# A change to a kernel

A Trainium2 kernel in raw Bass. Each change is traced through the code before it is run; then its result is given, and at the end why.

## The inputs

From the reference program:

~~~python
D_MODEL = 2048
BATCH = 1
SEQ = 256
DEPTH = 1
GRID_W = 64
CTX_LEN = 256
Q_BLOCK = 128
HEAD_DIM = 128
BRANCH_W = 512
N_BRANCHES = 4
MIX_W = N_BRANCHES * BRANCH_W
A_HEADS = 4
A_KV_HEADS = 2
B_HEADS = 4
NA_KH = 8
NA_KW = 16
C_HEADS = 4
C_KV_HEADS = 2
WINDOW = 128
D_HEADS = 4
MLA_KV_RANK = 512
MLA_NOPE = 128
MLA_ROPE = 64
MLA_V = 128
MLA_QK = MLA_NOPE + MLA_ROPE
ROPE_THETA = 10000.0
EPS = 1e-6
IN_SPLITS = (
    A_HEADS * HEAD_DIM, A_KV_HEADS * HEAD_DIM, A_KV_HEADS * HEAD_DIM, BRANCH_W,
    B_HEADS * HEAD_DIM, B_HEADS * HEAD_DIM, B_HEADS * HEAD_DIM, BRANCH_W,
    C_HEADS * HEAD_DIM, C_KV_HEADS * HEAD_DIM, C_KV_HEADS * HEAD_DIM, BRANCH_W,
    D_HEADS * MLA_QK, MLA_KV_RANK, MLA_ROPE, BRANCH_W,
)
IN_COLS = sum(IN_SPLITS)
PLE_DIM = 256
SSM_HEAD_DIM = 64
SSM_INNER = D_MODEL
SSM_HEADS = SSM_INNER // SSM_HEAD_DIM
SSM_GROUPS = 4
SSM_STATE = 128
SSM_CONV = 4
SSM_CHUNK = 128
SSM_HPG = SSM_HEADS // SSM_GROUPS
ATT_HEAD_DIM = 64
FFN_CONV = 3
def setup_inputs(seed=0):
    out = dict(first_inputs(seed))
    for name, value in second_inputs(seed + 1).items():
        if name != "x":
            out[name + "_2"] = value
    return out
def setup_inputs(seed=0):
    import zlib
    import numpy as np
    out = dict(_drawn_inputs(seed))
    spreads = {}
    factors = {'ctx': 3.539,
     'norm_g': 8.0,
     'b_ada': 8.0,
     'a_q_g': 8.0,
     'a_k_g': 8.0,
     'b_q_g': 8.0,
     'b_k_g': 8.0,
     'b_rpb': 8.0,
     'c_q_g': 8.0,
     'c_k_g': 8.0,
     'c_sink': 8.0,
     'd_q_g': 8.0,
     'd_k_g': 8.0,
     'd_kv_g': 8.0,
     'd_w_uk': 6.962,
     'attn_norm_g_2': 3.142,
     'conv_b_2': 28.072,
     'd_skip_2': 200.0,
     'ssm_norm_g_2': 37.776,
     'q_norm_g_2': 67.683,
     'k_norm_g_2': 8.0,
     'sinks_2': 200.0,
     'ffn_norm_g_2': 13.317,
     'ffn_conv_b_2': 13.267,
     'ple_norm_g_2': 200.0,
     'ple_post_g_2': 200.0}
    for name, (base, spread) in spreads.items():
        noise = np.random.default_rng([zlib.crc32(name.encode()), seed]).standard_normal(out[name].shape)
        drawn = base * np.exp(spread * noise) if base else spread * noise
        out[name] = __import__('jax').numpy.asarray(drawn.astype(out[name].dtype))
    for name, factor in factors.items():
        out[name] = (out[name] * factor).astype(out[name].dtype)
    return out
~~~

## The kernel

This version passes the check below. Parts that the changes do not touch are left out, as marked.

~~~python
from contextlib import ExitStack
import numpy as np
import concourse.bass as bass
from concourse import mybir
F32 = mybir.dt.float32
FR = mybir.dt.float32r
I32 = mybir.dt.int32
ALU = mybir.AluOpType
ACT = mybir.ActivationFunctionType
AX = mybir.AxisListType.X
P = 128
D = 2048
NT = 2
# ... lines 14 to 24 left out
JOBS1 = [(512, 512, 4, 0), (0, 512, 2, None), (1024, 512, 2, None),
# ... lines 26 to 28 left out
PCW = 2624
JOBS2 = ([(5152, 512, "T"), (5120, 32, "N")] + [(c, 512, "T") for c in range(5664, 8224, 512)]
         + [(c, 512, "F") for c in range(2048, 5120, 512)] + [(c, 512, "T") for c in range(0, 2048, 512)])
# ... lines 32 to 34 left out
def shape_constants():
# ... lines 36 to 46 left out
    for off, n in ((K_ROPEH, 64), (K_ROPER, 32)):
        f = n // 2
        inv = (np.float32(10000.0) ** (-np.arange(f, dtype=np.float32) / np.float32(f))).astype(np.float32)
        for t in range(NT):
# ... lines 51 to 53 left out
            c[:, off + 2 * n * t:off + 2 * n * t + n] = np.cos(ang)
            c[:, off + 2 * n * t + n:off + 2 * n * (t + 1)] = np.sin(ang)
# ... lines 56 to 77 left out
def build(nc, a, out):
    ctx = ExitStack()
    with ctx:
# ... lines 81 to 89 left out
        XH, XL = XHL[:, 0, :], XHL[:, 1, :]
        TMP = at("tmp", 51032, [P, 2, 512])
# ... lines 92 to 107 left out
        PX = at("px", 35840, [P, NT, IN1])
        PC = at("pc", 20480, [P, NT, PCW])
        RPB = [PX[0:64, h // 2, 2560 + 896 * (h % 2):3456 + 896 * (h % 2)].rearrange("p (r c) -> p r c", r=7)
               for h in range(4)]
        SQ = at("sq1", 49792, [P, 1024])
        RT = at("rope_tmp", 25728, [P, 4, 384])
# ... lines 114 to 124 left out
        RTAB = at("rope_tab", 51800, [P, 256])
# ... lines 126 to 134 left out
        Z = at("z", 12288, [P, NT, D])
# ... lines 136 to 173 left out
        PXH, PXL = at("p_hi", 49152, [P, 512], FR), at("p_lo", 49664, [P, 512], FR)
# ... lines 175 to 177 left out
        bank = [ctx.enter_context(nc.psum_tensor(f"bank{i}", [P, 512], F32)) for i in range(8)]
# ... lines 179 to 200 left out
        evac = sem("evac")
# ... lines 202 to 209 left out
        sc_done = sem("scores_done")
# ... lines 211 to 219 left out
        ht_copied = sem("heads_t_copied")
# ... lines 221 to 261 left out
        N_IN1, J_IN1 = 0, 8
        N_KV, J_KV = N_IN1 + 15 * 8, J_IN1 + 15
        N_O1, J_O1 = N_KV + 4, J_KV + 2
# ... lines 265 to 273 left out
        def banks_of(j):
            return bank[0:4] if j % 2 == 0 else bank[4:8]
# ... lines 276 to 283 left out
        def kv_banks(j):
            return banks_of(j + 1)
# ... lines 286 to 305 left out
        def tiles_of(phase):
            if phase == "in1":
                return [[(a["w_in"], 256 * g, 2, c, w) for g in range(8)] for c, w, _, _ in JOBS1]
            if phase == "kv":
                return [[(a[x], 256 * g, 2, 0, 512) for g in range(2)] for x in ("d_w_uk", "d_w_uv")]
            if phase == "o1":
                return [[(a["w_out"], 256 * g, 2, c, 512) for g in range(8)] for c in range(0, D, 512)]
            if phase == "in2":
                return [[(a["w_in_2"], 0, 16, c, w)] if w == 32 else
                        [(a["w_in_2"], 256 * g, 2, c, w) for g in range(8)] for c, w, _ in JOBS2]
            if phase == "o2":
                return [[(a["w_out_2"], 256 * g, 2, c, 512) for g in range(16)] for c in range(0, D, 512)]
            if phase == "dn":
                return [[(a["w_down_2"], 256 * g, 2, c, 512) for g in range(22)] for c in range(0, D, 512)]
            if phase == "pp":
                return [[(a["w_ple_proj_2"], 0, 2, c, 512)] for c in range(0, D, 512)]
            if phase == "pg":
# ... lines 323 to 327 left out
        for n, (jj, g) in enumerate(IN1_ORDER):
            TILES.append(floats(IN1_T[jj][g]))
            if g == 7:
                LAST[n] = J_IN1 + jj
        for first, jobs in ((N_KV, KV_T), (N_O1, O1_T),
# ... lines 333 to 335 left out
            for job in jobs:
                TILES.extend(floats(t) for t in job)
                LAST[len(TILES) - 1] = J_IN1 + len(LAST)
        assert N_END == len(TILES)
        QKV_JOBS = {1: "A", 4: "B", 8: "C"}
        GATE_JOBS = {2: "A", 6: "B", 9: "C"}
# ... lines 342 to 346 left out
        KVH = {"A": 2, "B": 4, "C": 2, "D": 4}
        COL = {"A": A0, "B": B0, "C": C0, "D": D0}
        PCC = {"A": 0, "B": 512, "C": 1536, "D": 2048}
        OCOL = {"A": 0, "B": 512, "C": 1024, "D": 1536}
        GCOL = {"A": 1024, "B": 3072, "C": 4608, "D": DG}
        SSQ = {"A": 48, "B": 96, "C": 136, "D": 72}
# ... lines 353 to 356 left out
        def kd(tt):
            return PX[:, tt % 2, 768 * (tt // 2):768 * (tt // 2) + 768].rearrange("p (h d) -> p h d", h=4)
        def vd(tt):
            return PX[:, tt, CKV:CKV + 512] if tt < 2 else PC[:, tt - 2, 2048:2560]
        def value1(m, h, blk):
# ... lines 362 to 364 left out
            if blk < 2:
                return PC[:, blk, PCC[m] + KVH[m] * P + j * P:PCC[m] + KVH[m] * P + (j + 1) * P]
            c = COL[m] + 512 + KVH[m] * P + j * P
            return PX[:, blk - 2, c:c + P]
        def key_rows(m, j, blk, lo, n):
            if m == "D":
                return kd((blk + 2) % 4)[:, j, lo:lo + n]
            if blk < 2:
                return PC[:, blk, PCC[m] + j * P + lo:PCC[m] + j * P + lo + n]
            c = COL[m] + 512 + j * P + lo
            return PX[:, blk - 2, c:c + n]
        def query_rows(m, h, t, lo, n):
            hd = 192 if m == "D" else P
            c = COL[m] + h * hd + lo
            return PX[:, t, c:c + n]
        QTS = {"A": QT, "B": QT, "C": QTR, "D": QTD}
# ... lines 381 to 385 left out
        def key_group(m, j, lo, n, dst):
            return [key_rows(m, j, blk, lo, n) for blk in range(4)], dst
# ... lines 388 to 430 left out
        ROUNDS = {
# ... lines 432 to 434 left out
            R_KV: [([PX[:, t, CKV + k * P:CKV + (k + 1) * P] for t in range(NT)]
                    + [PC[:, t, 2048 + k * P:2048 + (k + 1) * P] for t in range(NT)],
# ... lines 437 to 445 left out
        def _(sp):
            def load(n, dst, src, slot, first=False):
                if not first:
                    sp.wait_ge(lo_ready, n - (RING - 1))
                sp.dma_start(dst, src).then_inc(w_in[slot], 16)
# ... lines 451 to 474 left out
            for n in range(6, N_KV):
# ... lines 476 to 479 left out
            for first, jobs in ((N_KV, KV_T), (N_O1, O1_T), (N_IN2, IN2_T), (N_O2, O2_T), (N_PP, PP_T)):
# ... lines 481 to 502 left out
        def _(g):
# ... lines 504 to 509 left out
            def roots(col, n, size, ready=None):
# ... lines 511 to 516 left out
                own(nc.gpsimd.tensor_scalar(s, s, 1.0 / size, EPS, ALU.mult, ALU.add))
# ... lines 518 to 521 left out
            def roots_h():
# ... lines 523 to 525 left out
                own(nc.gpsimd.tensor_tensor(v[:, :, 0:2], v[:, :, 0:2], v[:, :, 2:4], ALU.add))
                s = ST[:, 40:42]
                own(nc.gpsimd.tensor_tensor(s.rearrange("p (t j) -> p t j", j=1), v[:, :, 0:1], v[:, :, 1:2], ALU.add))
                own(nc.gpsimd.tensor_scalar(s, s, 1.0 / D, EPS, ALU.mult, ALU.add))
# ... lines 530 to 539 left out
            own(nc.gpsimd.tensor_scalar(ST[:, 32:34], ST[:, 32:34], 1.0 / D, EPS, ALU.mult, ALU.add))
# ... lines 541 to 547 left out
            g.dma_start(RTAB[:, :], a["const"][:, K_ROPEH:K_ROPEH + 256]).then_inc(s_tabh, 16)
            own(nc.gpsimd.memset(PX[0:64, :, 2560:4352], 0.0))
# ... lines 550 to 552 left out
            g.dma_start(rpb_dram.rearrange("p (t c) -> p t c", t=NT), PX[0:64, :, 2560:4352]).then_inc(s_rpb, 16)
            roots(SSQ["A"], 16, P)
            roots(SSQ["B"], 24, P)
# ... lines 556 to 565 left out
            own(nc.gpsimd.tensor_scalar(dq, dq, 1.0 / 192, EPS, ALU.mult, ALU.add))
            nc.gpsimd.tensor_tensor(dq, dq, half[:, 0:8], ALU.pow).then_inc(s_dqr, 1)
            roots(36, 4, 512)
            g.wait_ge(tile_used, N_KV)
# ... lines 570 to 613 left out
        def _(act):
# ... lines 615 to 623 left out
            def copy(dst, src):
                return nc.scalar.activation(dst, src, ACT.Copy)
            def phase(first, end, copy_out, later=None, moving=None, begin=None):
                for n in range(begin or first + 2, end + 2):
                    if moving is not None and n - 2 - first < len(ROUNDS[moving]):
                        one_round(moving, n - 2 - first)
                    split(n)
                    if n - 2 in LAST:
                        act.wait_ge(tile_used, n - 1)
                        copy_out(LAST[n - 2])
                    for back in range(3, 14):
                        if later and n - back in LAST and n - back >= first:
                            later(LAST[n - back], back)
# ... lines 637 to 639 left out
            def one_round(first, k):
                r, (_, pieces, place) = first + k, ROUNDS[first][k]
                act.wait_ge(tr, r + 1)
                if pieces[0][3] is not None and r % 2 == 1:
                    if r >= 2:
                        act.wait_ge(xl_ready, r - 1)
                    for c0, c1, scale, shift in pieces:
                        ins = nc.scalar.activation(TMP[:, 1, c0:c1], round_bank(r)[:, c0:c1], ACT.Identity, scale=scale,
                                                   bias=shift)
                    own(ins)
                    copy(XH[:, place:place + 512], TMP[:, 1, :]).then_inc(xh_ready, 1)
                    return
                for c0, c1, scale, shift in pieces:
                    dst, src = (PXH if first == R_PP else XH)[:, place + c0:place + c1], round_bank(r)[:, c0:c1]
                    if scale is None:
                        ins = copy(dst, src)
                    elif shift is None:
                        ins = nc.scalar.activation(dst, src, ACT.Copy, scale=scale)
                    else:
                        ins = nc.scalar.activation(dst, src, ACT.Identity, scale=scale, bias=shift)
# ... lines 660 to 669 stand in the diff
                        if t == 0 or k < 3:
                            own(ins)
                    if k == 3:
                        ins.then_inc(sums, 1)
                return f
            def groups(first, todo, b0=6):
                for k, (src, dst) in enumerate(todo, first):
                    act.wait_ge(ht, k + 1)
                    n = dst.shape[0]
                    b = bank[b0 + k % 2][0:n, :]
                    if len(dst.shape) == 3:
                        b = b.rearrange("p (a c) -> p a c", a=dst.shape[1])
                    copy(dst, b).then_inc(ht_copied, 1)
            def prob(u, s_of, width, nh, sink, buf):
                act.wait_ge(nm_ready, u + 1)
                if u >= 2:
                    act.wait_ge(pt_done, u - 1)
                for i in range(nh):
                    ins = nc.scalar.activation(buf[:, u % 2, i * width:(i + 1) * width],
                                               score_bank(u)[:, i * width:(i + 1) * width], ACT.Exp,
# ... lines 690 to 739 left out
            split(8)
            def out_in1(j):
                c, w, nt, pc = JOBS1[j - J_IN1]
                if j == J_IN1:
                    act.wait_ge(s_modc, 4)
                if j == J_IN1 + 5:
                    act.wait_ge(s_rpb, 16)
                if j == J_IN1 + 10:
                    act.wait_ge(s_gcols, 1)
                for tt in range(nt):
                    dst = PX[:, tt, c:c + w] if tt < NT else PC[:, tt - NT, pc:pc + w]
                    ins = copy(dst, banks_of(j)[tt][:, 0:w])
                ins.then_inc(evac, 1)
            def gate_exp(m, k):
                act.wait_ge(sums, k)
                nc.scalar.activation(SQ[:, :].rearrange("p (t n) -> p t n", t=NT),
                                     PX[:, :, GCOL[m]:GCOL[m] + 512], ACT.Tanh, scale=0.5).then_inc(se_exp, 1)
            def later_in1(j, back):
                m = GATE_JOBS.get(j - J_IN1)
# ... lines 759 to 765 stand in the diff
            def attend1(first, end, begun=False):
                if not begun:
                    prob1(first)
                for u in range(first, end):
                    if u + 1 < end:
                        prob1(u + 1)
                    copy_pt(u, PT)
                    if 2 <= u <= 5:
                        one_round(R_KV, u - 2)
                    if u == 6:
                        gate_exp("D", 5)
                    for k in GROUPS_AT.get(u, ()):
                        groups(k, GROUPS1[k:k + 1])
            groups(0, GROUPS1[0:4])
            attend1(0, 8)
            def out_kv(j):
                if j == J_KV:
                    act.wait_ge(o_done, 8)
                    for tt in range(4):
                        ins = copy(kd(tt)[:, :, 0:P], kv_banks(j)[tt][:, :].rearrange("p (h d) -> p h d", h=4))
                else:
                    for tt in range(2, 4):
                        ins = copy(vd(tt), kv_banks(j)[tt][:, :])
                ins.then_inc(evac, 1)
            def later_kv(j, back):
                if j == J_KV and back == 3:
                    groups(4, GROUPS1[4:10], 2)
            phase(N_KV, N_O1 - 1, out_kv, later_kv)
# ... lines 794 to 796 left out
            out_kv(J_KV + 1)
# ... lines 798 to 807 left out
            phase(N_O1, N_IN2, gate_rows, later_o1, R_O1)
            job_squares(J_O1, JUNK)(J_O1 + 3, 3)
            def out_in2(j):
                c, w, kind = JOBS2[j - J_IN2]
                b = banks_of(j)
                if j == J_IN2:
                    act.wait_ge(rstd, 7)
                if kind == "N":
                    copy(DTF[0:32, :], b[0][0:32, 0:256]).then_inc(dt_rows, 1)
                    return
                if kind == "F":
# ... lines 819 to 822 left out
                for t in range(NT):
                    if c < 2048:
                        dst = Z[:, t, c:c + w]
                    elif c < 7200:
                        dst = Q2[:, t, c - 5152:c - 5152 + w]
                    else:
                        dst = KV2[:, t, c - 7200:c - 7200 + w]
                    ins = nc.scalar.activation(dst, b[t][:, 0:w], ACT.Copy, scale=ST[:, 40 + t:41 + t])
                ins.then_inc(evac, 1)
            def later_in2(j, back):
                c, w, kind = JOBS2[j - J_IN2]
                if w == 32 and back == 3:
                    act.wait_ge(dt_t, 1)
                    for t in range(NT):
                        ins = nc.scalar.activation(DTR[:, t, :], banks_of(j)[1][:, 32 * t:32 * t + 32], ACT.Copy,
# ... lines 838 to 843 left out
                    act.wait_ge(s_dt_v, 1)
                    own(nc.scalar.activation(DT_E, DT_T, ACT.Exp))
                    nc.scalar.activation(DT_EA, S2[:, 32:64], ACT.Exp)
                    nc.scalar.activation(DT_L, DT_E, ACT.Ln, bias=1.0).then_inc(s_dt_a, 1)
                if w == 32 and back == 6:
                    act.wait_ge(s_ang, 1)
                    nc.scalar.activation(SIN, ANG, ACT.Sin)
                    nc.scalar.activation(COS, ANG2, ACT.Sin).then_inc(s_sin, 1)
                if c < 2048 and back == 3:
                    act.wait_ge(evac, j + 1)
                    if c:
                        act.wait_ge(z_done, c // W)
                    nc.scalar.activation(ZE[:, :, :], Z[:, :, c:c + W], ACT.Tanh, scale=0.5).then_inc(se_exp, 1)
                if kind == "F" and back == 5:
                    q = (c - 2048) // W
                    act.wait_ge(xb_ready, q + 1)
                    if q >= 2:
                        act.wait_ge(cv_used, q - 1)
                    for i in range(4):
                        k = 4 * q + i
# ... lines 864 to 870 stand in the diff
            for n in range(N_IN2 + 2, N_IN2 + 5):
                split(n)
            one_round(R_IN2, 6)
            one_round(R_IN2, 7)
            def decay(b):
                act.wait_ge(seg_ps, b + 1)
                if b >= 3:
                    act.wait_ge(y_mm, b - 2)
                nc.scalar.activation(m_ring(b), bank[b % 4][:, :].rearrange("p (h l) -> p h l", h=4),
                                     ACT.Exp).then_inc(seg_e, 1)
            def states_step(i):
                if i == 5:
                    act.wait_ge(s_dt_v, 3)
                    nc.scalar.activation(DEC, DL, ACT.Exp)
                    nc.scalar.activation(E1, CS[:, 32:64], ACT.Exp).then_inc(s_dt_a, 1)
                if i == 6:
                    act.wait_ge(s_hs, 16)
                if 6 <= i < 15:
                    groups(HT_XS + i - 6, XS_GROUPS[i - 6:i - 5])
                if i in (22, 23):
# ... lines 891 to 896 left out
            phase(N_IN2, NZ, out_in2, later_in2, begin=N_IN2 + 5)
            for n in range(NZ + 2, N_O2 + 2):
                phase(N_IN2, n - 1, out_in2, later_in2, begin=n)
# ... lines 900 to 966 left out
            phase(N_O2, N_PP, lambda j: None, later_o2, R_O2)
# ... lines 968 to 978 left out
            GB, UB = banks_of(J_UP), banks_of(J_UP + 1)
# ... lines 980 to 1021 left out
            phase(N_DN + 2, N_PG, lambda j: None, later_dn, begin=N_DN + 9)
# ... lines 1023 to 1036 left out
            def out_pg(j):
                if j > J_PG:
                    act.wait_ge(evac, j)
                for t in range(NT):
                    ins = nc.scalar.activation(SG[:, t, :], banks_of(j)[t][:, :], ACT.Tanh, scale=ST[:, 42 + t:43 + t])
                ins.then_inc(se_exp, 1)
            phase(N_PG, N_END, out_pg, begin=N_PG + 7)
        @block.vector
        def _(dve):
            own = Chain(dve, v_own)
            tt_, ts_, stt = nc.vector.tensor_tensor, nc.vector.tensor_scalar, nc.vector.scalar_tensor_tensor
            def lo(n, slot, size):
                dve.wait_ge(hi_ready, n + 1)
                tt_(wlo[:, slot, 0:size], raw[:, slot, 0:size], whi[:, slot, 0:size].bitcast(F32),
                    ALU.subtract).then_inc(lo_ready, 1)
# ... lines 1052 to 1054 left out
            def phase(first, end, copy_out=None, later=None, moving=None, begin=None):
                for n in range(begin or first + 2, end + 2):
                    if moving is not None and (moving in (R_O1, R_O2)) <= n - 2 - first < len(ROUNDS[moving]):
                        one_round(moving, n - 2 - first)
                    split(n)
                    for gate_no in GATE_AT.get(n - 1, ()):
                        gate_tile(gate_no)
                    if n == N_IN1 + 77:
                        gate_columns()
                    if copy_out and n - 2 in LAST:
                        dve.wait_ge(tile_used, n - 1)
                        copy_out(LAST[n - 2])
                    for back in range(3, 14):
                        if later and n - back in LAST and n - back >= first:
                            later(LAST[n - back], back)
# ... lines 1070 to 1072 left out
            def one_round(first, k):
                r, (_, pieces, place) = first + k, ROUNDS[first][k]
                dve.wait_ge(xh_ready, r + 1)
                if pieces[0][3] is not None and r % 2 == 0:
                    if r >= 2:
                        dve.wait_ge(xl_ready, r - 1)
                    for c0, c1, scale, shift in pieces:
                        ins = ts_(TMP[:, r % 2, c0:c1], round_bank(r)[:, c0:c1], scale, shift, ALU.mult, ALU.add)
                    own(ins)
                if pieces[0][3] is not None:
                    tt_(XL[:, place:place + 512], TMP[:, r % 2, :], XH[:, place:place + 512].bitcast(F32),
                        ALU.subtract).then_inc(xl_ready, 1)
                    return
                xh, xl = (PXH, PXL) if first == R_PP else (XH, XL)
                for c0, c1, scale, _ in pieces:
                    lo_, hi_ = xl[:, place + c0:place + c1], xh[:, place + c0:place + c1].bitcast(F32)
                    src = round_bank(r)[:, c0:c1]
                    if scale is None:
                        ins = tt_(lo_, src, hi_, ALU.subtract)
                    else:
                        ins = stt(lo_, src, scale, hi_, ALU.mult, ALU.subtract)
                ins.then_inc(xl_ready, 1)
            def silu_from_tanh(t, x):
                own(stt(t, t, 1.0, x, ALU.add, ALU.mult))
                return ts_(x, t, 0.5, None, ALU.mult)
            def heads3(ap, nh):
                return ap.rearrange("p (h d) -> p h d", h=nh)
            def per_head(col, nh, hd):
                return ST[:, col:col + nh].rearrange("p (h d) -> p h d", d=1).to_broadcast([P, nh, hd])
            def over_heads(ap, nh):
                return ap.rearrange("p (h d) -> p h d", h=1).to_broadcast([P, nh, ap.shape[1]])
            def squares(src, col, scratch):
                nh, hd = src.shape[1], src.shape[2]
                q = heads3(scratch[:, 0:nh * hd], nh)
                own(tt_(q, src, src, ALU.mult))
                own(nc.vector.tensor_reduce(ST[:, col:col + nh], q, AX, ALU.add))
            def scale_heads(src, col, gains):
                h = 0
                for n, gain in gains:
                    for k in range(h, h + n):
# ... lines 1113 to 1129 stand in the diff
            nc.vector.tensor_copy(CT.rearrange("p (k w) -> p w k", w=2),
                                  bank[4][:, 0:32].rearrange("p (w k) -> p w k", w=2))
            dve.wait_ge(s_ones, 1)
            nc.vector.tensor_copy(CT32[:, :, 0:2].rearrange("p k w -> p w k"),
                                  bank[4][:, 0:32].rearrange("p (w k) -> p w k", w=2)).then_inc(s_ctc, 1)
            dve.wait_ge(s_xrs, 1)
            for t in range(NT):
                ts_(H0N[:, t, :], H0N[:, t, :], ST[:, 32 + t:33 + t], None, ALU.mult)
            dve.wait_ge(rstd, 1)
            for t in range(NT):
                ins = ts_(CX[:, t, :], CX[:, t, :], ST[:, 34 + t:35 + t], None, ALU.mult)
            ins.then_inc(xn_ready, 1)
            dve.wait_ge(s_colp, 1)
            nc.vector.tensor_copy(COLS[:, 0:124], bank[5][:, 0:124])
            ts_(COLS[:, 128:224], bank[5][:, 128:224], 0.5, None, ALU.mult)
            own(nc.vector.tensor_copy(COLS[:, 224:256], bank[5][:, 224:256]))
            own(ts_(COLS[:, 80:104], COLS[:, 80:104], 0.5, None, ALU.mult))
            dve.sem_inc(s_cols, 1)
            def mod_columns(i):
                dve.wait_ge(s_modc, i + 1)
# ... lines 1150 to 1153 left out
                own(tt_(sb, b[:, 0], pair(MCOL_B[:, 16 + 4 * i:20 + 4 * i]), ALU.add))
                tt_(bb, b[:, 1], pair(MCOL_B[:, 4 * i:4 * i + 4]), ALU.add)
                own(stt(sb, sb, 1.0, pair(COLS[:, 4 * i:4 * i + 4]), ALU.add, ALU.mult))
# ... lines 1157 to 1172 left out
            def gate_tile(g):
                c, k = g // 8, 2 * (g % 8)
                dve.wait_ge(gw_in[g % 2], 16 * (g // 2 + 1))
                for i in range(2):
# ... lines 1177 to 1179 left out
                    else:
                        ins = stt(GACC[c][:, :], w, s, GACC[c][:, :], ALU.mult, ALU.add)
                    own(ins)
                dve.sem_inc(gw_used, 1)
            def gate_columns():
                dve.wait_ge(s_gc, 1)
                own(tt_(GCOLS, bank[7][:, 0:32].rearrange("p (k w) -> p k w", w=2)[:, :, 0], GCOL_B, ALU.add))
                dve.sem_inc(s_gcols, 1)
            gains = {"A": (G1B[:, 0:128], G1B[:, 128:256]), "B": (G1B[:, 256:384], G1B[:, 384:512]),
                     "C": (G1B[:, 512:640], G1B[:, 640:768]), "D": (G1D[:, 0:192], G1D[:, 192:384])}
            def qk_parts(m):
                nk = KVH[m]
                if m == "D":
                    return ([(heads3(PX[:, t, D0:D0 + 768], 4), 4, SSQ[m] + 4 * t, t) for t in range(NT)]
                            + [(kd(tt), 0, SSQ[m] + 8 + 4 * tt, tt if tt < NT else None) for tt in range(4)])
                return ([(heads3(PX[:, t, COL[m]:COL[m] + 512 + nk * P], 4 + nk), 4, SSQ[m] + (4 + nk) * t, t)
                         for t in range(NT)]
                        + [(heads3(PC[:, t, PCC[m]:PCC[m] + nk * P], nk), 0, SSQ[m] + (4 + nk) * NT + nk * t, None)
                           for t in range(NT)])
            def head_squares(m, i):
                src, _, col, _ = qk_parts(m)[i]
                squares(src, col, SQ)
            def head_scale(m, i):
# ... lines 1203 to 1214 stand in the diff
            def negmax(u, nh, width, scale, masked, nsink):
                dve.wait_ge(sc_done, u + 1)
                if masked is not None:
                    cols, mask = masked
                    own(tt_(cols, cols, mask, ALU.add))
                own(nc.vector.tensor_reduce(MX[:, u % 4, 0:nh],
                                            score_bank(u)[:, :].rearrange("p (h k) -> p h k", h=nh), AX, ALU.max))
                if nsink is None:
                    ts_(NM[:, u % 4, 0:nh], MX[:, u % 4, 0:nh], -scale, None, ALU.mult).then_inc(nm_ready, 1)
                    return
                own(stt(NM[:, u % 4, 0:nh], MX[:, u % 4, 0:nh], -scale, nsink, ALU.mult, ALU.min))
                tt_(MX[:, u % 4, 0:nh], NM[:, u % 4, 0:nh], nsink, ALU.subtract).then_inc(nm_ready, 1)
            def denominator(u, nh, sink):
                dve.wait_ge(ex_done, u + 1)
                if sink:
                    own(tt_(SM[:, u % 4, 0:nh], SM[:, u % 4, 0:nh], ES[:, u % 4, 0:nh], ALU.add))
                own(nc.vector.reciprocal(RS[:, u % 4, 0:nh], SM[:, u % 4, 0:nh]))
                dve.wait_ge(pv_done, u + 1)
            def scores1(u):
                m, h, t = UNITS1[u]
                s = bank[u % 2]
                masked = None
                if m == "B":
# ... lines 1238 to 1242 left out
            def output1(u):
                m, h, t = UNITS1[u]
                denominator(u, 1, m == "C")
                stt(O1[:, t, OCOL[m] + h * P:OCOL[m] + (h + 1) * P], output_bank(u)[:, 0:P], RS[:, u % 4, 0:1],
                    PX[:, t, GCOL[m] + h * P:GCOL[m] + (h + 1) * P], ALU.mult, ALU.mult).then_inc(o_done, 1)
            def key_scale(h, tts):
                for tt in tts:
                    k = kd(tt)[:, h, :]
                    col = SSQ["D"] + 8 + 4 * tt + h
                    ins = stt(k, k, ST[:, col:col + 1], gains["D"][1], ALU.mult, ALU.mult)
                own(ins)
            def key_rope(pair, t):
                rope(kd(t)[:, 2 * pair:2 * pair + 2, P:192], RTABD[:, 64 * t:32 + 64 * t],
                     RTABD[:, 32 + 64 * t:64 + 64 * t], RT)
# ... lines 1257 to 1279 left out
                        dve.sem_inc(kd_ready, 1)
                if end == 32:
                    one_round(R_O1, 0)
                output1(end - 1)
            LATENT = [PX[:, tt, CKV:CKV + 512] if tt < 2 else PC[:, tt - 2, 2048:2560] for tt in range(4)]
            def later_in1(j, back):
                jj = j - J_IN1
                if jj in QKV_JOBS:
                    m = QKV_JOBS[jj]
                    if back == 3:
                        if m == "A":
                            dve.wait_ge(s_tabh, 7 * 16)
                        dve.wait_ge(evac, j + 1)
                    if back in (3, 4):
                        head_squares(m, back - 3)
                    if back == 5:
                        head_squares(m, 2)
                        head_squares(m, 3)
                        dve.sem_inc(sums, 1)
                    if back == 8:
# ... lines 1300 to 1307 stand in the diff
                        dve.sem_inc(hd_ready, 1)
                if jj == 11:
                    if back == 3:
                        dve.wait_ge(evac, j + 1)
                    if back in (5, 6):
                        head_squares("D", back - 5)
                    if back == 6:
                        dve.sem_inc(s_dq, 1)
                    if back == 9:
                        dve.wait_ge(s_dqr, 1)
                        dve.wait_ge(s_tab, 6 * 16)
                    if back in (9, 11):
                        head_scale("D", (back - 9) // 2)
                    if back in (10, 12):
                        head_rope("D", (back - 10) // 2)
                    if back == 12:
                        dve.sem_inc(hd_ready, 1)
                if jj in GATE_JOBS and back == 5:
                    gate(GATE_JOBS[jj], 2 + MIX.index(GATE_JOBS[jj]))
                if jj == 13:
                    if back == 3:
                        dve.wait_ge(evac, j + 1)
                    if back in (3, 4, 5, 6):
                        squares(heads3(LATENT[back - 3], 1), 36 + back - 3, SQ)
                    if back == 6:
                        dve.sem_inc(sums, 1)
                    if back == 9:
                        dve.wait_ge(rstd, 5)
# ... lines 1336 to 1342 stand in the diff
                src = PX[:, tt, DROPE:DROPE + 64] if tt < 2 else PC[:, tt - 2, 2560:2624]
                ins = nc.vector.tensor_copy(kd(tt)[:, :, P:192], over_heads(src, 4))
            own(ins)
            dve.wait_ge(s_bm, 16 * 16)
            for t in range(NT):
                v = BM[:, t].rearrange("p h r c -> p (h r) c")
                ins = stt(v, v, 1.0 / S128, over_heads(BMK[:, :], 16), ALU.mult, ALU.add)
            own(ins)
            own(ts_(SNK1[:, 4:8], SNK1[:, 0:4], -1.0, None, ALU.mult))
            def later_kv(j, back):
                if j == J_KV and back == 3:
                    dve.wait_ge(evac, J_KV + 1)
                    for tt in range(4):
                        head_squares("D", 2 + tt)
                    dve.sem_inc(sums, 1)
            def out_kv(j):
                if j == J_KV + 1:
                    for tt in range(2):
                        ins = nc.vector.tensor_copy(vd(tt), kv_banks(j)[tt][:, :])
                    ins.then_inc(s_uv, 1)
            phase(N_KV, N_O1 - 1, out_kv, later_kv)
# ... lines 1364 to 1367 left out
            out_kv(J_KV + 1)
            attend1(8, 32, True)
            def out_o1(j):
# ... lines 1371 to 1375 left out
                for t in range(NT):
                    ins = tt_(TMP[:, t, :], banks_of(j)[t][:, :], GATE[:, c:c + W], ALU.mult)
                own(ins)
                ins = tt_(H[:, :, c:c + W], H[:, :, c:c + W], TMP[:, :, :], ALU.add)
# ... lines 1380 to 1383 left out
            phase(N_O1, N_IN2, out_o1, later_o1, R_O1)
            def normalize(src, col, parts, dst):
                for k in parts:
                    c = k * W
                    for t in range(NT):
                        ins = ts_(dst[:, t, c:c + W], src[:, t, c:c + W], ST[:, col + t:col + t + 1], None, ALU.mult)
                    ins.then_inc(xn_ready, 1)
            def dt_part(back):
                if back == 3:
                    dve.wait_ge(s_t5, 9 * 16)
                    dve.wait_ge(evac, J_IN2 + 2)
                    own(tt_(DT_V, DTR, S2[:, 0:32].rearrange("p (a h) -> p a h", a=1).to_broadcast([P, NT, 32]),
                            ALU.add))
# ... lines 1397 to 1402 left out
                if back == 4:
# ... lines 1404 to 1406 left out
                    for part in (6.28125, 0.0019350051879882812, 3.019915981956753e-07):
                        own(stt(ANG, ANG_K, -part, ANG, ALU.mult, ALU.add))
                if back == 5:
# ... lines 1410 to 1412 left out
                    ts_(ANG2, ANG2, float(np.pi / 2), None, ALU.add).then_inc(s_ang, 1)
                if back == 7:
                    dve.wait_ge(s_dt_a, 1)
                    own(stt(DT, DT_V, 0.0, DT_L, ALU.max, ALU.add))
# ... lines 1417 to 1420 left out
            def qk_part(k, j, back):
# ... lines 1422 to 1428 left out
                if back == 4:
                    nc.vector.tensor_reduce(ST[:, QK2 + 16 * k:QK2 + 16 * k + 16], heads3(SQ2[:, :], 16), AX,
                                            ALU.add).then_inc(sums, 1)
# ... lines 1432 to 1440 left out
                if back == 8:
                    if k == 0:
                        dve.wait_ge(s_sin, 1)
                    for t in range(NT):
                        rope(heads[t][:, :, 0:16], COS_[:, t, :], SIN_[:, t, :], RT2)
                    if k == 4:
                        dve.sem_inc(qk_ready, 1)
            def later_in2(j, back):
                c, w, kind = JOBS2[j - J_IN2]
# ... lines 1450 to 1457 left out
                if kind != "F":
                    return
                q = (c - 2048) // W
                if back == 3:
                    dve.wait_ge(low_copied, q + 1)
                    for i in range(4):
                        x = xbc(4 * q + i)[:, 0, :]
                        ins = tt_(x, banks_of(j)[i][:, 0:256], x, ALU.add)
# ... lines 1466 to 1473 left out
                if back in (6, 7, 8):
# ... lines 1475 to 1477 left out
                    for i in range(4):
# ... lines 1479 to 1481 left out
                        ins = stt(y[:, tap:256], x[:, 0:256 - tap], wt, y[:, tap:256], ALU.mult, ALU.add)
# ... lines 1483 to 1486 left out
                if back == 11:
                    dve.wait_ge(cve_ready, q + 1)
                    own(stt(xbc(4 * q, 4), CVE[:, q % 2], 1.0, CV[:, q % 2], ALU.add, ALU.mult))
# ... lines 1490 to 1508 left out
            def states_step(i):
                if i == 3:
                    dve.wait_ge(s_cs, 1)
                    own(nc.vector.tensor_copy(CS, bank[2][:, 0:96]))
                    tt_(DL, CS[:, 64:96], CS[:, 0:32], ALU.subtract).then_inc(s_dt_v, 1)
# ... lines 1514 to 1535 left out
                if i in (25, 26, 28, 29):
# ... lines 1537 to 1542 left out
                    own(tt_(Y[:, 1, k * W:(k + 1) * W], Y[:, 1, k * W:(k + 1) * W], YO[:, :], ALU.add))
# ... lines 1544 to 1546 left out
            phase(N_IN2, NZ, None, later_in2, begin=N_IN2 + 5)
            for n in range(NZ + 2, N_O2 + 2):
                phase(N_IN2, n - 1, None, later_in2, begin=n)
                states_step(n - NZ)
            def add_y(k):
# ... lines 1552 to 1554 left out
                own(tt_(yv, bank[6 + k % 2][:, :], yv, ALU.add))
# ... lines 1556 to 1596 left out
            def add_h(first):
                def f(j):
                    c = (j - first) * W
                    for t in range(NT):
                        h = H[:, t, c:c + W]
                        ins = tt_(h, banks_of(j)[t][:, :], h, ALU.add)
# ... lines 1603 to 1608 left out
            phase(N_O2, N_PP, add_h(J_O2), later_o2, R_O2)
# ... lines 1610 to 1620 left out
            def whole(b4, count):
                dve.wait_ge(low_copied, count)
                for f in range(4):
                    ins = tt_(UX[:, f, :], b4[f][:, 0:256], UX[:, f, :], ALU.add)
                own(ins)
                dve.sem_inc(evac, 1)
            def conv3(acc, chunk, part):
                def tap(k, i):
                    x, y = UX[:, i, :], acc[:, i, :]
                    wt = FC[:, bass.ds(chunk + ((2 - k) * 88 + i), 1)]
                    if k == 0:
                        return ts_(y, x, wt, FC[:, bass.ds(chunk + (264 + i), 1)], ALU.mult, ALU.add)
                    return stt(y[:, k:256], x[:, 0:256 - k], wt, y[:, k:256], ALU.mult, ALU.add)
# ... lines 1634 to 1642 left out
            def after_up(pair, part):
# ... lines 1644 to 1647 left out
                if part == 4:
                    dve.wait_ge(e_ready, pair + 1)
                    own(stt(EG[:, :, :], EG[:, :, :], 1.0, AG[:, :, :], ALU.add, ALU.mult))
                if part == 5:
                    stt(EG[:, :, :], EG[:, :, :], 0.5, AU[:, :, :], ALU.mult, ALU.mult).then_inc(ff_ready, 1)
            def low_product(pair, place):
                dve.wait_ge(ff_hi, pair + 1)
                sl = bass.ds(place, 1024) if not isinstance(place, int) else slice(place, place + 1024)
                tt_(XL[:, sl].rearrange("p (c t) -> p c t", c=4), EG[:, :, :],
                    XH[:, sl].bitcast(F32).rearrange("p (c t) -> p c t", c=4), ALU.subtract).then_inc(ff_lo, 1)
# ... lines 1658 to 1665 left out
            GB, UB = banks_of(J_UP), banks_of(J_UP + 1)
# ... lines 1667 to 1696 left out
            phase(N_DN + 2, N_PG, add_h(J_DN), later_dn, begin=N_DN + 9)
# ... lines 1698 to 1701 left out
            def out_pg(j):
# ... lines 1703 to 1711 left out
                own(stt(SG[:, :, :], SG[:, :, :], 1.0, PE_[:, :, c:c + W], ALU.add, ALU.mult))
                stt(H[:, :, c:c + W], SG[:, :, :], 0.5, H[:, :, c:c + W], ALU.mult, ALU.add).then_inc(evac, 1)
            phase(N_PG, N_END, out_pg, begin=N_PG + 5)
        @block.tensor
        def _(pe):
# ... lines 1717 to 1720 left out
            def token_major(b4, nt, t, k0, last, stride, base, width, slot, xh=XH, xl=XL, c0=0):
                for c in range(c0, t):
# ... lines 1723 to 1725 left out
                    for tt in range(nt):
                        o = base + k * stride + tt * P
                        for i, (x, w) in enumerate(((xl, wh), (xh, wh), (xh, wl))):
                            ins = mm(b4[tt][:, 0:width], x[:, o:o + P], w, start=k == 0 and i == 0,
# ... lines 1730 to 1762 left out
            def jobs(first, j0, tiles, stride, base=0, kinds=None, nts=None, moving=None, normalized=None):
                n = first
                for jj, job in enumerate(tiles):
# ... lines 1766 to 1770 left out
                    for t in job:
# ... lines 1772 to 1796 left out
                        if kinds and kinds[jj] == "N":
                            tile(n, n % RING, lambda: narrow(banks_of(j)[0], n % RING, base))
                        elif kinds and kinds[jj] == "F":
                            tile(n, n % RING, lambda: feature_major(banks_of(j), t[2], k0, last, n % RING, base))
                        else:
                            tile(n, n % RING, lambda: token_major(banks_of(j), nts[jj] if nts else NT, t[2], k0, last,
# ... lines 1803 to 1824 left out
                        if n == N_IN2 + 8:
                            pe.wait_ge(rstd, 7)
                            for tt in range(NT):
                                ins = mm(bank[2][:, tt * P:(tt + 1) * P], ST[:, 40 + tt:41 + tt].to_broadcast([P, P]),
                                         ID[:, :], start=True, stop=True)
                            ins.then_inc(rb_ps, 1)
                        if n == N_IN2 + 10:
                            pe.wait_ge(dt_rows, 1)
                            for tt in range(NT):
                                ins = nc.tensor.transpose(banks_of(J_IN2 + 1)[1][:, 32 * tt:32 * tt + 32],
                                                          DTF[0:32, tt * P:(tt + 1) * P], ID[0:32, 0:32])
# ... lines 1836 to 1882 left out
            def in1_tile(n):
                jj, g = IN1_ORDER[n]
                pe.wait_ge(xl_ready, R_X + 2 * g + 2)
                tile(n, n % RING, lambda: token_major(banks_of(J_IN1 + jj), JOBS1[jj][2], 2, 2 * g, KD - 1, 512, 0, 512,
# ... lines 1887 to 1920 left out
            pe.wait_ge(evac, J_IN1)
# ... lines 1922 to 1924 left out
            jobs(16, J_IN1 + 2, IN1_T[2:], 512, 0, nts=[j[2] for j in JOBS1[2:]])
# ... lines 1926 to 1947 left out
            def attend1(first, end, begun=False):
# ... lines 1949 to 1956 left out
                    if u + 2 < end:
                        scores1(u + 2)
                    if u == 9:
                        pe.wait_ge(s_uv, 1)
                        pe.wait_ge(evac, J_O1)
                    if u > first:
                        values1(u - 1)
                    if 4 <= u <= 5:
                        one_round(R_KV, u - 2)
                    if u == 31:
                        for k in range(3):
                            one_round(R_O1, k)
                    for k in GROUPS_AT.get(u, ()):
                        if k == 10:
                            pe.wait_ge(hd_ready, 3)
                        if k == 14:
                            pe.wait_ge(hd_ready, 4)
                        if k in (16, 22):
                            pe.wait_ge(kd_ready, k // 11)
                        groups(k, GROUPS1[k:k + 1])
# ... lines 1977 to 1982 stand in the diff
                j, g = J_KV + (n - N_KV) // 2, (n - N_KV) % 2
                if n == N_KV + 2:
                    pe.wait_ge(o_done, 8)
                if n == N_KV + 3:
                    pe.wait_ge(hd_ready, 2)
                    pe.wait_ge(evac, J_KV + 1)
                    groups(4, GROUPS1[4:10], 2)
                if n < N_KV + 3:
                    tile(n, n % RING, lambda: token_major(kv_banks(j), 4, 2, 2 * g, 3, 512, 0, 512, n % RING))
                    continue
                pe.wait_ge(lo_ready, n + 1)
                token_major(kv_banks(j), 4, 1, 2 * g, 3, 512, 0, 512, n % RING)
                scores1(8)
                scores1(9)
                token_major(kv_banks(j), 4, 2, 2 * g, 3, 512, 0, 512, n % RING, c0=1).then_inc(tile_used, 1)
            attend1(8, 32, True)
            pe.wait_ge(o_done, 31)
            jobs(N_O1, J_O1, O1_T, 256, moving=R_O1)
            TRI, SLT, ONE = KC2[:, 256:384], KC2[:, 384:512], KC2[:, 512:640]
            def seg(b):
# ... lines 2003 to 2145 left out
            def up_job(j, n, counted):
                pe.wait_ge(evac, counted(j - 1, 2))
                for g in range(8):
# ... lines 2149 to 2155 left out
                    tile(counted(n + g, 16), (n + g) % RING,
                         lambda: feature_major(banks_of(j), 2, 2 * g, KD - 1, (n + g) % RING))
# ... lines 2158 to 2165 left out
def kernel(**inputs):
# ... lines 2167 to 2174 left out
    for name, value in {**inputs, "const": shape_constants()}.items():
# ... lines 2176 to 2182 left out
        aps[name] = nc.dram_tensor(f"in_{name}", v.shape, mybir.dt.from_np(v.dtype), kind="ExternalInput").ap()
    out = nc.dram_tensor("out", (1, NT * P, D), F32, kind="ExternalOutput").ap()
# ... lines 2185 to 2187 left out
~~~

## The check

Each version is built for the chip and then run in the instruction-level simulator with its race detector on. The run must end, and the outputs must be finite and agree with the reference within bounds. A version can fail by a data race, a semaphore race, a deadlock, NaN or inf, wrong values, a read of memory that it has not written, or a refusal by the build. The simulator fills memory that was never written with NaN and refuses most reads of bytes that still belong to an earlier tile.

## Change 1, to the kernel above

~~~diff
--- before.py
+++ after.py
@@ -660,10 +660,10 @@
                 ins.then_inc(xh_ready, 1)
             def job_squares(first, junk):
                 def f(j, back):
-                    if back != 3:
+                    k = j - first
+                    if back != (4 if k < 3 else 3):
                         return
                     act.wait_ge(evac, j + 1)
-                    k = j - first
                     for t in range(NT):
                         ins = nc.scalar.activation(junk[:, 0:W], H[:, t, k * W:(k + 1) * W], ACT.Square,
                                                    accum_out=ST[:, 112 + 4 * t + k:113 + 4 * t + k])
@@ -759,7 +759,7 @@
                 if m and back == 3:
                     act.wait_ge(evac, j + 1)
                     gate_exp(m, 2 + MIX.index(m))
-            phase(N_IN1, N_KV, out_in1, later_in1, begin=9)
+            phase(N_IN1, N_KV, lambda j: j < J_KV - 1 and out_in1(j), later_in1, begin=9)
             def prob1(u):
                 m, _, _ = UNITS1[u]
                 prob(u, S192 if m == "D" else S128, 512, 1, m == "C", PR)
@@ -864,7 +864,7 @@
                         ins = nc.scalar.activation(CV[:, q % 2, i:i + 1, :], xbc(k), ACT.Identity,
                                                    scale=COLS[:, 200 + k:201 + k], bias=COLS[:, 80 + k:81 + k])
                     ins.then_inc(tap0, 1)
-                if kind == "F" and back == 10:
+                if kind == "F" and back == 9:
                     q = (c - 2048) // W
                     act.wait_ge(cv_ready, q + 1)
                     nc.scalar.activation(CVE[:, q % 2], CV[:, q % 2], ACT.Tanh).then_inc(cve_ready, 1)
@@ -1113,17 +1113,19 @@
                         ins = stt(src[:, k, :], src[:, k, :], ST[:, col + k:col + k + 1], gain, ALU.mult, ALU.mult)
                     h += n
                 own(ins)
-            def rope(src, cos, sin, tmp):
+            def rope(src, cos, sin, tmp, halves=(0, 1)):
                 nh, n = src.shape[1], src.shape[2] // 2
                 x1, x2 = src[:, :, 0:n], src[:, :, n:2 * n]
                 c, s = over_heads(cos, nh), over_heads(sin, nh)
                 v = [heads3(tmp[:, k, 0:nh * n], nh) for k in range(4)]
-                tt_(v[0], x1, c, ALU.mult)
-                tt_(v[1], x2, s, ALU.mult)
-                tt_(v[2], x1, s, ALU.mult)
-                own(tt_(v[3], x2, c, ALU.mult))
-                tt_(x1, v[0], v[1], ALU.subtract)
-                own(tt_(x2, v[2], v[3], ALU.add))
+                if 0 in halves:
+                    tt_(v[0], x1, c, ALU.mult)
+                    tt_(v[1], x2, s, ALU.mult)
+                    tt_(v[2], x1, s, ALU.mult)
+                    own(tt_(v[3], x2, c, ALU.mult))
+                if 1 in halves:
+                    tt_(x1, v[0], v[1], ALU.subtract)
+                    own(tt_(x2, v[2], v[3], ALU.add))
             dve.wait_ge(se_exp, 1)
             silu_from_tanh(CE[0:32, :], CROW[0:32, :]).then_inc(s_silc, 1)
             dve.wait_ge(s_ct, 1)
@@ -1203,12 +1205,12 @@
                 src, nq, col, _ = qk_parts(m)[i]
                 nk = src.shape[1] - nq
                 scale_heads(src, col, ([(nq, gains[m][0])] if nq else []) + ([(nk, gains[m][1])] if nk else []))
-            def head_rope(m, i):
+            def head_rope(m, i, halves=(0, 1)):
                 src, _, _, t = qk_parts(m)[i]
                 if m == "D":
                     rope(src[:, :, P:192], RTABD[:, 64 * t:32 + 64 * t], RTABD[:, 32 + 64 * t:64 + 64 * t], RT)
                 else:
-                    rope(src, RTAB[:, 128 * t:128 * t + 64], RTAB[:, 128 * t + 64:128 * t + 128], RT)
+                    rope(src, RTAB[:, 128 * t:128 * t + 64], RTAB[:, 128 * t + 64:128 * t + 128], RT, halves)
             def gate(m, k):
                 dve.wait_ge(se_exp, k)
                 own(silu_from_tanh(SQ[:, :].rearrange("p (t n) -> p t n", t=NT), PX[:, :, GCOL[m]:GCOL[m] + 512]))
@@ -1300,8 +1302,8 @@
                         dve.wait_ge(rstd, 2 + MIX.index(m))
                     if back in (8, 10):
                         head_scale(m, (back - 8) // 2)
-                    if back in (9, 11) and m != "B":
-                        head_rope(m, (back - 9) // 2)
+                    if 9 <= back <= 12 and m != "B":
+                        head_rope(m, (back - 9) // 2, ((back - 9) % 2,))
                     if back == 12:
                         head_scale(m, 2)
                         head_scale(m, 3)
@@ -1336,7 +1338,15 @@
                         for tt in range(4):
                             ins = ts_(LATENT[tt], LATENT[tt], ST[:, 36 + tt:37 + tt], None, ALU.mult)
                         ins.then_inc(xn_ready, 1)
-            phase(N_IN1, N_KV, None, later_in1, begin=9)
+            def out_in1(j):
+                if j == J_KV - 1:
+                    c, w, nt, pc = JOBS1[j - J_IN1]
+                    dve.wait_ge(evac, j)
+                    for tt in range(nt):
+                        dst = PX[:, tt, c:c + w] if tt < NT else PC[:, tt - NT, pc:pc + w]
+                        ins = nc.vector.tensor_copy(dst, banks_of(j)[tt][:, 0:w])
+                    ins.then_inc(evac, 1)
+            phase(N_IN1, N_KV, out_in1, later_in1, begin=9)
             attend1(0, 8)
             dve.wait_ge(o_done, 8)
             for tt in range(4):
@@ -1977,6 +1987,7 @@
                 values1(end - 1)
             pe.wait_ge(hd_ready, 1)
             groups(0, GROUPS1[0:4])
+            pe.wait_ge(evac, J_KV)
             attend1(0, 8)
             pe.wait_ge(xl_ready, R_O1)
             for n in range(N_KV, N_O1):
~~~

### Trace

**Step 1. The hunks in order.**
a) `job_squares`: ACT's sums of squares for k<3 run at back 4 instead of 3. Touches `junk`, `H`, `ST`, `evac`, `sums`.
b) ACT's `phase(N_IN1, ...)`: its copy-out skips job J_KV-1. Touches `PX`/`PC`, job banks, `evac`.
c) ACT's tanh into `CVE`: back 10 becomes 9. Touches `CV`, `CVE`, `cv_ready`, `cve_ready`.
d) `rope` is split into product and sum halves over `tmp` (RT).
e) `head_rope` passes `halves`, except for D.
f) `later_in1`: ropes at backs 9 to 12 instead of 9 and 11.
g) DVE gains `out_in1` for job J_KV-1 and a copy-out in its in1 phase.
h) PE gains `pe.wait_ge(evac, J_KV)` before `attend1(0, 8)`.

**Step 2. Squares.** Does any k drop out? In O1, job k ends at tile N_O1+8k+7, so k=0,1,2 run at n=N_O1+11, +19, +27. The phase ends at n=N_IN2+1, with four jobs of 8 tiles before N_IN2. The hand call `job_squares(J_O1, JUNK)(J_O1 + 3, 3)` has k=3 and back 3, which still passes the test. O2 and DN jobs have 16 and 22 tiles, so back 4 fits there as well. `evac >= j+1` is easier to meet one tile later, and `sums` still comes only from k=3, after the others on ACT's FIFO. The `later_o1` wrapper is left out, so whether it filters back itself cannot be read; no printed line does.

**Step 3. CVE.** ACT at back 9 waits `cv_ready >= q+1`. The printed DVE taps are at `back in (6, 7, 8)`; the increment itself lies in the omitted lines before `if back == 11`. An increment at back 8 or 9 is reached with DVE needing only ACT's split of the same n, which ACT issues before its later-calls. Only an increment at back 10 would close a cycle, and the taps finish at 8. For slot reuse, `CVE[:, q % 2]` was last read by DVE for q-2 at back 11; F jobs are 8 tiles apart, so that read is at n+11-16, and ACT's back 5 already waits `cv_used >= q-1`. Where `cv_used` rises is not printed. If that point follows the back 11 read, moving the write from 10 to 9 stays after that wait.

**Step 4. Rope trips.** For m=A with the job ending at tile 15: n=24 (back 9) does scale 0? No: `back in (8, 10)` scales i=0 at n=23; n=24 writes RT with i=0 products; n=25 scales i=1, then takes i=0 differences; n=26 does i=1 products; n=27 does i=1 differences, then `head_scale(m, 2)` and (3), then `hd_ready`. So i=1 is scaled before its products, and i=0 products are consumed before i=1 rewrites RT. The product half ends in `own(tt_(v[3]...))`, so the later reads are ordered; the sum half ends in `own(tt_(x2...))`, before the `hd_ready` increment. B remains excluded.

**Step 5. Does RT survive the gap?** RT is now live over a `split` and possibly `gate_tile`. Could another rope use intervene? C's job 8 ends at tile 71, so its ropes are n=80..83; D's job 11 ends at 95, so its ropes are at n=105 and 107; A's are far earlier. Squares and gates use SQ at 49792..50816, while RT is 25728..27264 and PC ends at 20480+5248=25728. The first gate accumulator stays live across A's ropes; any sharing of its bytes with RT would already have been destroyed by whole-rope writes. That risk closes, as far as the printed layout goes.

**Step 6. The moved copy: index and count.** J_KV=8+15=23, so the moved job is j=22, jj=14, with last tile 119. The phase covers n=9..121, and n=121 gives n-2=119 in LAST. DVE waits `tile_used >= 120`, then `evac >= 22`, set by ACT's copy of j=21 at n=113. The copy raises `evac` to 23. ACT still waits `tile_used`, calls the lambda, and gets False. Exactly one copy and one increment remain.

**Step 7. Can `evac` be met by different increments?** ACT's increment to 22 precedes DVE's through the new wait. ACT's next is `out_kv(J_KV)`, behind `act.wait_ge(o_done, 8)`; `o_done` comes from DVE's `output1`, after the copy in DVE's stream. The Trainium skill states VectorE's queue is strict FIFO, so the order holds: ACT, DVE, ACT.

**Step 8. Bank reuse.** j=22 is even, so `banks_of` gives bank 0:4; `scores1` uses `bank[u % 2]`, banks 0 and 1. ACT's former copy could be ordered by its later `ht_copied` increments; these no longer say anything about DVE's read. The PSUM page makes a simultaneous PE write and DVE read of one bank and quadrant a collision. `pe.wait_ge(evac, J_KV)` needs 23, reachable only by DVE's completed copy, and stands before the first score. The four `groups` before it use banks 6 and 7 (`b0=6`), disjoint from 0:4. The order of those against j=21's copy did not involve j=22's copy in the printed lines.

**Step 9. Readers of the copied data.** Jobs 10 to 14 cover D's columns, and D's gate is read by `gate_exp("D", 5)` on ACT at u=6. Is `sums >= 5` enough? Job 13 raises `sums` at back 6, n=117, before DVE's copy at 121, so that wait does not order it. However, ACT at u=6 has already called `prob1(6)` or further, which waits `nm_ready >= 7`; `negmax` runs on DVE inside `attend1`, after the copy, behind `own` waits. That orders the read. DVE's own gate step follows `dve.wait_ge(se_exp, k)`, hence the same chain. If job 14 is instead the rope columns, their DVE reader follows `dve.wait_ge(o_done, 8)`. Both possibilities close.

**Step 10. New DVE waits.** `copy_out` is now set, so DVE waits `tile_used >= n-1` at every job end. At n=25 it needs tile 23 finished; PE needs `lo_ready` 24, given at DVE's n=23. A cycle needs PE to wait before tile n-2 for something DVE does after n. Gate tiles run before the wait in the same trip; `gate_columns` at 77 and job 10's ACT copy at n=89 leave room. ACT's sums wait for C at n=82 is fed at DVE n=76. At n=121, PE has all of tile 119's inputs, and `evac >= 22` is ACT's n=113. PE's `gw_used` wait is not printed; no cycle shows.

**Step 11. Legality.** `tensor_copy` from PSUM to SBUF on DVE has one PSUM input and 512 columns at most, which the rules allow. No allocation grows.

**Step 12. Forecast.** No printed line yields a fault. The riskiest new access is PE's score write into banks 0 and 1 against DVE's read, closed by `pe.wait_ge(evac, J_KV)`; next is ACT's gate read, closed by `nm_ready`. Remaining doubt sits in omitted wrappers and the place of `cv_ready`. The version is expected to pass.

Verdict before the run: it passes the check (chance of passing: 83 in 100).

### Result

The version passed the check. It also gave the right result on a Trainium2 chip.

## Why change 1 passed

A near version failed with a data race:

~~~text
PsumBankConflict: PSUM bank conflict (core 0): PE WRITE(bank0) and the earlier DVE READ(bank0) both use PSUM bank 0, partitions 0-31, and nothing orders them: the earlier instruction is DVE instruction #390 and engine PE is only synchronized with DVE instructions through #383.
Prior Instruction I-5148 : DVE TensorCopy wait:S[evac]>=22 out=[dt.float32@px_83_set+6464:[[13952, 128], [1, 512]]] in=[dt.float32@bank0_set:[[512, 128], [1, 512]]] 
[cut]
~~~

From that version to this one:

~~~diff
--- before.py
+++ after.py
@@ -1988,4 +1988,5 @@
             pe.wait_ge(hd_ready, 1)
             groups(0, GROUPS1[0:4])
+            pe.wait_ge(evac, J_KV)
             attend1(0, 8)
             pe.wait_ge(xl_ready, R_O1)
~~~

The riskiest edit hands the copy-out of in1 job 22 (`J_KV - 1`) from ACT to DVE. Job 22 is even, so `banks_of` puts it in banks 0 to 3, and `scores1` then writes `bank[u % 2]`, banks 0 and 1, on PE. While ACT made the copy, its later `ht_copied` increments on the same queue likely also told PE that those banks were free (PE's waits in `groups` are not printed). They say nothing of a DVE read.

The added `pe.wait_ge(evac, J_KV)` supplies that edge. It needs 23; ACT's job 21 copy gives 22, DVE waits for that with `dve.wait_ge(evac, j)`, and only DVE's finished copy raises it to 23. ACT's next increment lies behind `o_done`, so it cannot fill the count.

The near version lacks only this line. Its message names exactly the pair: a DVE TensorCopy with `wait:S[evac]>=22` reading bank0, then a PE write to bank0, with PE synchronized with DVE only through #383 of #390. The deciding rule is the PSUM skill page's: two engines on one bank and quadrant at once collide, so the accesses need a semaphore. The wait also puts every score, and through `sc_done` and `nm_ready` ACT's gate read, after the copy.

The trace in hindsight. The forecast was right. Step 8 decided it: it asked whether PE's score write could meet DVE's read of bank 0 and closed that with `pe.wait_ge(evac, J_KV)`, the line the near version lacks. Step 9 left open which columns job 14 fills; the message shows a copy 512 wide at `px` +6464, so the 64 rope columns are excluded. The place of `cv_ready` and `cv_used` (step 3) and PE's `gw_used` wait (step 10) rested on left-out lines; the pass shows no deadlock or race there. Step 9's reason holds by itself, DVE's `nm_ready` coming after the copy: PE's `evac` wait, followed by `sc_done` and `nm_ready`, also orders the gate read.

To carry over. When a PSUM copy-out moves to another engine, check that the engine that next writes those banks waits, directly or through other engines' waits, on a completion increment of the new reader, since waits on the old reader's later work no longer cover it by themselves.
